# A change to a kernel

A Trainium2 kernel in raw Bass. Each change is traced through the code before it is run; then its result is given, and at the end why.

## The inputs

From the reference program:

~~~python
D_MODEL = 1024
BATCH = 1
SEQ = 512
DEPTH = 1
D_MIX = D_MODEL
D_ATTN = D_MIX // 2
D_LRU = D_MIX - D_ATTN
HEAD_DIM = 64
N_ATTN_HEADS = D_ATTN // HEAD_DIM
N_LRU_BLOCKS = 8
LRU_BLOCK = D_LRU // N_LRU_BLOCKS
CONV_WIDTH = 4
LRU_C = 8.0
Q_BLOCK = 128
N_GROUPS = 4
EXPERTS_PER_GROUP = 4
N_EXPERTS = N_GROUPS * EXPERTS_PER_GROUP
TOP_K_IN_GROUP = 2
D_EXPERT = D_MODEL // 2
LN_EPS = 1e-5
RMS_EPS = 1e-6
NEG_INF = -1e30
DEEPNORM_ALPHA = (2.0 * DEPTH) ** 0.25
DEEPNORM_BETA = (8.0 * DEPTH) ** -0.25
D_IN = 3 * D_ATTN + N_ATTN_HEADS + 2 * D_LRU
_first_inputs = first_inputs
_narrow_inputs = first_inputs
DEPTH_2 = 2
GRID_W = 64
N_MEM = 256
NA_HEADS = 6
NA_KH = 8
NA_KW = 16
DIL_PAIRS = ((128, 1), (512, 4), (2048, 16))
DIL_HEADS_PER_GROUP = 2
DIL_HEADS = 6
MEM_HEADS = 4
D_A = 384
D_B = 384
D_B_OUT = 128
D_M = 256
N_BRANCH = 3
D_IN_2 = 3 * D_A + 3 * D_B + D_M + N_BRANCH * D_MODEL
D_FF = 2816
CONV_W = 3
NEG_INF_2 = -1e30
_drawn_inputs = setup_inputs
def setup_inputs(seed=0):
    out = dict(first_inputs(seed))
    for name, value in second_inputs(seed + 1).items():
        if name != "x":
            out[name + "_2"] = value
    return out
def setup_inputs(seed=0):
    import zlib
    import numpy as np
    out = dict(_drawn_inputs(seed))
    spreads = {}
    factors = {'mem_norm_g_2': 8.0,
     'g_pre_mix_2': 4.793,
     'b_gate_2': 7.853,
     'g_post_mix_2': 5.947,
     'g_pre_ffn_2': 4.384,
     'conv_b_2': 8.0,
     'g_post_ffn_2': 6.268}
    for name, (base, spread) in spreads.items():
        noise = np.random.default_rng([zlib.crc32(name.encode()), seed]).standard_normal(out[name].shape)
        drawn = base * np.exp(spread * noise) if base else spread * noise
        out[name] = __import__('jax').numpy.asarray(drawn.astype(out[name].dtype))
    for name, factor in factors.items():
        out[name] = (out[name] * factor).astype(out[name].dtype)
    return out
~~~

## The kernel

This version passes the check below. Parts that the changes do not touch are left out, as marked.

~~~python
from contextlib import ExitStack
import numpy as np
import concourse.bass as bass
from concourse import mybir
F32 = mybir.dt.float32
U32 = mybir.dt.uint32
ALU = mybir.AluOpType
ACT = mybir.ActivationFunctionType
AX_X = mybir.AxisListType.X
P = 128
S = 512
D = 1024
KB = D // P
TT = S // P
DH = 64
D_ATTN = 512
HEADS = 8
CONV = 4
N_GROUPS, PER_GROUP = 4, 4
EXPERTS = N_GROUPS * PER_GROUP
# ... lines 21 to 30 left out
MEM_HEADS, N_MEM = 4, 256
D_A, D_B, D_M = 384, 384, 256
D_FF = 2816
FB = D_FF // P
MASKED = -1e30
# ... lines 36 to 53 stand in the diff
    "L": [(f"qk{m}", KB) for m in range(14)] + [("va3", 4 * KB), ("vb3", 2 * KB)]
    + [(f"km{m}", KB) for m in range(2)] + [("vm1", 2 * KB)]
    + [x for m in range(KB) for x in ((f"g0.{m}", KB), (f"ba{m}", 3), (f"g1.{m}", KB), (f"bb{m}", 1),
                                      (f"g2.{m}", KB), (f"bm{m}", 2))]
    + [(f"out{m}", KB) for m in range(KB)]
    + [(f"{n}{j}", KB) for j in range(FB) for n in ("a", "b")]
    + [(f"down{m}", FB) for m in range(KB)],
# ... lines 61 to 67 stand in the diff
    "O": [f"{n}{e}{i}" for e in range(2) for n, i in TILE_GROUPS],
    "B": [f"yt{m}" for m in range(KB)],
    "L": [f"qk{m}" for m in range(14)] + [f"va{t}" for t in range(TT)] + [f"vb{r}" for r in range(4)]
    + ["km0", "km1", "vm0", "vm1"]
    + [f"{n}{m}" for m in range(KB) for n in ("g0.", "ba", "g1.", "bb", "g2.", "bm")]
    + [f"out{m}" for m in range(KB)] + [f"{n}{j}" for j in range(FB) for n in ("a", "b")]
    + [f"down{m}" for m in range(KB)],
}
M_TRIPS = EXPERTS // TILES_PER_TRIP
TRIPS = {"A": 1, "M": M_TRIPS, "O": 0, "B": 1, "L": LAYERS}
ORDER = ["A", "M", "O", "B", "L"]
LAST_USE = {ph: [n for n, k in s for _ in range(k)] for ph, s in STREAM.items()}
CHUNKS = {ph: len(b) // PER_CHUNK for ph, b in LAST_USE.items()}
FIRST_CHUNK = {"A": 0, "M": CHUNKS["A"], "L": CHUNKS["A"] + M_TRIPS * CHUNKS["M"]}
N_CHUNKS = FIRST_CHUNK["L"] + LAYERS * CHUNKS["L"]
BLOCK0 = {}
for _ph, _s in STREAM.items():
    _n = 0
    BLOCK0[_ph] = {}
    for _name, _k in _s:
        BLOCK0[_ph].setdefault(_name, _n)
        _n += _k
BLOCK0["A"]["v0"] = BLOCK0["A"]["v3"]
BLOCK0["O"] = BLOCK0["M"]
BLOCK0["L"]["va0"], BLOCK0["L"]["vb0"], BLOCK0["L"]["vm0"] = (BLOCK0["L"][n] for n in ("va3", "vb3", "vm1"))
# ... lines 93 to 100 left out
ROUNDS = {ph: [(i, c, min(4, key_chunks(x[0], x[3]) - c)) for i, x in enumerate(tl)
               for c in range(0, key_chunks(x[0], x[3]), 4)] for ph, tl in TILES.items()}
ROUNDS_OF = {ph: [[j for j, x in enumerate(rs) if x[0] == i] for i in range(len(TILES[ph]))]
# ... lines 104 to 125 left out
class Signal:
    def __init__(self, sem, events, unit=1):
        self.sem, self.unit = sem, unit
        self.events = {ph: list(events.get(ph, [])) for ph in ORDER}
        self.index = {ph: {e: i for i, e in enumerate(v)} for ph, v in self.events.items()}
# ... lines 131 to 139 left out
    def by(self, ph, event):
        return self.sem, self.count(ph, self.index[ph.name][event] + 1)
    def before(self, ph, event):
        return self.sem, self.count(ph, self.index[ph.name][event])
    def on(self, ph, event):
        assert event in self.index[ph.name] and event not in self.seen[ph.name], event
        self.seen[ph.name].add(event)
        return self.sem, self.unit
    def done(self):
        for ph in ORDER:
            assert self.seen[ph] == set(self.events[ph]), (self.sem, ph)
def build(nc, weights, slots_in, slots_out, xT_in, memT_in, vec_in, lvec_in, small_in, route_w_in, route_b_in, na_bias_in,
          const_in, dil_in, out):
    with ExitStack() as ctx:
# ... lines 154 to 157 left out
        ring = sb("ring", [P, RING, PER_CHUNK * P])
# ... lines 159 to 162 left out
        ob = sb("ob", [P, 6, S])
# ... lines 164 to 172 left out
        ones = sb("ones", [P, P])
# ... lines 174 to 184 left out
        silu_c = sb("silu_c", [P, KB])
# ... lines 186 to 190 left out
        earlier = consts[:, 2 * P:3 * P]
# ... lines 192 to 215 left out
        ob_flat = ob[:, :, :].rearrange("p a b -> p (a b)")
# ... lines 217 to 228 left out
        zeros = ob[:, 0:2, :].rearrange("p a b -> p (a b)")
        xt = y[:, 0:2, :].rearrange("p a b -> p (a b)")
        xg = [y[:, 4 + 2 * i:6 + 2 * i, :].rearrange("p a (c q) -> p (a c) q", q=P) for i in range(2)]
        xg_flat = [y[:, 4 + 2 * i:6 + 2 * i, :] for i in range(2)]
        hid = [ob[:, i, :] for i in range(2)]
# ... lines 234 to 239 stand in the diff
        va = big[:, 15:19, :]
        vb = big[:, 19:21, :].rearrange("p a b -> p (a b)").rearrange("p (r n) -> p r n", r=4)
        vm = big[:, 21, :].rearrange("p (a b) -> p a b", a=2)
        oa, obb, om = ob[:, 0:3, :], ob[:, 3:4, :], ob[:, 4:6, :]
        ffa = [ob[:, i, :] for i in range(2)]
        ffb = [ob[:, 2 + i, :] for i in range(2)]
        ffg = [ob[:, 4 + i, :] for i in range(2)]
        def pb(name, n):
            return ctx.enter_context(nc.psum_tensor(name, [P, n, S], F32))
        lin = pb("lin", 2)
# ... lines 250 to 257 left out
        dve_step, act_step, pool_step = sem("dve_step"), sem("act_step"), sem("pool_step")
        chunk_in = [sem(f"chunk_in{s}") for s in range(RING)]
        bank_of = {ph: {g: i % 2 for i, g in enumerate(gs)} for ph, gs in LIN.items()}
        assert all(len(g) % 2 == 0 for g in LIN.values())
        lin_full = [Signal(sem(f"lin_full{b}"), {ph: g[b::2] for ph, g in LIN.items() if ph != "O"}) for b in range(2)]
        lin_free = [Signal(sem(f"lin_free{b}"), {ph: g[b::2] for ph, g in LIN.items() if ph != "O"}) for b in range(2)]
        o_full = [Signal(sem(f"spill_full{b}"), {"O": LIN["O"][b::2]}) for b in range(2)]
        o_free = [Signal(sem(f"spill_free{b}"), {"A": [("table", "trips")[b]], "O": LIN["O"][b::2]}) for b in range(2)]
# ... lines 266 to 268 left out
        signals = lin_full + lin_free + o_full + o_free
        def filled(ph, g):
            return (o_full if ph.name == "O" else lin_full)[bank_of[ph.name][g]]
        def emptied(ph, g):
            return (o_free if ph.name == "O" else lin_free)[bank_of[ph.name][g]]
        def signal(name, **events):
            s = Signal(sem(name), events)
            signals.append(s)
            return s
# ... lines 278 to 281 left out
        squares = signal("squares", A=each(["ln1", "mem"], 8) + each(["lru", "attn"], 4) + each(["ln2", "ln3"], 8),
                         B=each(["ln4"], 8), L=each(LS, 8))
        mean_full = signal("mean_full", A=NA_, B=["ln4"])
        centred = signal("centred", A=each(NA_, 8), B=each(["ln4"], 8))
        var_full = signal("var_full", A=["ln1", "mem", "lru", "attn", "ln2", "ln3"], B=["ln4"], L=LS)
        sd_ready = signal("sd_ready", A=["ln1", "mem", "lru", "attn", "ln2", "ln3"], B=["ln4"], L=LS)
        rstd_ready = signal("rstd_ready", A=["ln1", "mem", "lru", "attn", "ln2", "ln3"], B=["ln4"], L=LS)
        normed = signal("normed", A=each(["ln1", "mem"], 8) + each(["lru", "attn"], 4) + each(["ln2", "ln3"], 8),
                        B=each(["ln4"], 8), L=each(["pre_mix", "pre_ffn"], 8))
        affine = signal("affine", A=each(NA_, 8), B=each(["ln4"], 8))
# ... lines 292 to 297 stand in the diff
        score_step = signal("score_step", A=[(i, s) for i in tiles["A"] for s in range(3)],
                            L=[(i, s) for i in tiles["L"] for s in range({"na": 0, "dil": 2, "mem": 1}[TILES["L"][i][0]])])
        scored = signal("scored", **tiles)
        exp_done = signal("exp_done", **tiles)
        rden_ready = signal("rden_ready", **tiles)
        p_ready = signal("p_ready", **tiles)
        t_done = signal("t_done", **rounds)
        pt_ready = signal("pt_ready", **rounds)
        pv_done = signal("pv_done", **rounds)
        o_out = signal("o_out", **OUTS)
        nab_ready = signal("nab_ready", L=list(range(NA_HEADS)))
        f_step = signal("f_step", A=["abs", "exp", "ln", "ls", "cum", "neg"])
        sp_step = signal("sp_step", A=["neg", "abs", "exp", "ln", "sp", "c", "nc"])
        pad_done = signal("pad_done", A=[0])
        conv = signal("conv", A=[(m, s) for m in range(4) for s in range(CONV)])
        lru_act = signal("lru_act", A=[(s, m) for s in ("a", "th", "a2", "sqrt") for m in range(4)])
        lru_dve = signal("lru_dve", A=[(s, m) for s in ("u2", "igx", "u", "scan", "out") for m in range(4)])
        route_exp = signal("route_exp", A=[0])
        route_sub = signal("route_sub", A=[0])
        zeros_ready = signal("zeros_ready", A=[0])
        route_ready = signal("route_ready", A=["chosen", "slots"])
        picked_sum = signal("picked_sum", B=[(t, i) for t in range(TT) for i in range(2)])
        merge_step = signal("merge_step", L=list(range(KB)))
        merged = signal("merged", L=list(range(KB)))
        upd = signal("upd", L=each(["post_mix", "post_ffn"], 8))
        conv_c = signal("conv_c", L=[(n, j) for j in range(FB) for n in ("a", "b")])
        conv_l = signal("conv_l", L=[(n, j) for j in range(FB) for n in ("a", "b")])
        gelu_ready = signal("gelu_ready", L=list(range(FB)))
        ff_ready = signal("ff_ready", L=list(range(FB)))
        A, B = Phase("A"), Phase("B")
        def chunk_value(ph, c):
            n = FIRST_CHUNK.get(ph.name, 0) + c
            v = 16 * (n // RING + 1)
            if ph.name == "O":
                return c % TILE_CHUNKS, spill_in[c % TILE_CHUNKS], ph.reg * 32 + 16 * (c // TILE_CHUNKS + 1)
            if ph.reg is not None:
                assert CHUNKS[ph.name] % RING == 0
                v = ph.reg * (16 * CHUNKS[ph.name] // RING) + v
            return n % RING, chunk_in[n % RING], v
        block = ctx.enter_context(nc.Block())
        @block.sync
        def _(sp):
            def load(c):
# ... lines 341 to 347 stand in the diff
                load(c)
            with sp.Fori(0, M_TRIPS - 1) as g:
                ph = Phase("M", g)
                for c in range(CHUNKS["M"]):
                    used(ph, c)
                    n = FIRST_CHUNK["M"] + RING + c
                    sp.dma_start(ring[:, n % RING, :], weights[g * CHUNKS["M"] + n]).then_inc(chunk_in[n % RING], 16)
            def used_last(name, c):
                g = LAST_USE[name][(c + 1) * PER_CHUNK - 1]
                s = lin_full[bank_of[name][g]]
                sp.wait_ge(s.sem, s.count(Phase(name), (TRIPS[name] - 1) * len(s.events[name]) + s.index[name][g] + 1))
            for c in range(CHUNKS["M"] - RING):
                used_last("M", c)
                load(FIRST_CHUNK["M"] + (M_TRIPS - 1) * CHUNKS["M"] + RING + c)
            def spill_load(tile):
                e = sp.value_load(spill[0:1, bass.ds(tile, 1)], min_val=0, max_val=EXPERTS - 1)
                return lambda s: sp.dma_start(ring[:, s, :], weights[e * TILE_CHUNKS + (FIRST_CHUNK["M"] + s)]).then_inc(
                    spill_in[s], 16)
            for b in range(2):
                sp.wait_ge(*o_free[b].by(A, ("table", "trips")[b]))
            n_trips = sp.value_load(trips[0:1, 0:1], min_val=1, max_val=MAX_TRIPS)
            fetch = spill_load(0)
            first = FIRST_CHUNK["M"] + (M_TRIPS - 1) * CHUNKS["M"]
            for s in range(TILE_CHUNKS):
                used_last("M", [c for c in range(CHUNKS["M"]) if (first + c) % RING == s][-1])
                fetch(s)
            with sp.Fori(0, n_trips) as j:
                ph = Phase("O", j)
                for u in range(2):
                    fetch = spill_load(j * 2 + (u + 1))
                    for s in range(TILE_CHUNKS):
                        g = LAST_USE["M"][(u * TILE_CHUNKS + s + 1) * PER_CHUNK - 1]
                        sp.wait_ge(*filled(ph, g).by(ph, g))
                        fetch(s)
            for c in range(RING):
                n = FIRST_CHUNK["L"] + c
                if n % RING < TILE_CHUNKS:
                    sp.wait_ge(spill_in[n % RING], n_trips * 32 + 16)
                else:
                    used_last("M", [k for k in range(CHUNKS["M"]) if (first + k) % RING == n % RING][-1])
                load(n)
            with sp.Fori(0, LAYERS - 1) as l:
                ph = Phase("L", l)
                for c in range(CHUNKS["L"]):
                    used(ph, c)
                    n = FIRST_CHUNK["L"] + RING + c
                    sp.dma_start(ring[:, n % RING, :], weights[l * CHUNKS["L"] + n]).then_inc(chunk_in[n % RING], 16)
# ... lines 395 to 398 left out
        def _(pe):
            seen = set()
            def wblock(ph, n, width=P):
                c = n // PER_CHUNK
                slot, s, v = chunk_value(ph, c)
                if (ph.name, c) not in seen:
                    seen.add((ph.name, c))
                    pe.wait_ge(s, v)
                o = (n % PER_CHUNK) * P
                return ring[:, slot, o:o + width]
            def open_bank(ph, g):
                b = bank_of[ph.name][g]
# ... lines 411 to 414 left out
            def linear(ph, g, rhs, kb=KB, n=S, wait=None, first=None):
                acc = open_bank(ph, g)
                n0 = BLOCK0[ph.name][g]
                for k in range(kb):
                    w = wblock(ph, n0 + k)
                    if wait:
                        wait(k)
                    mm = pe.matmul(acc[:, 0:n], w, rhs(k), start=(k == 0), stop=(k == kb - 1))
                mm.then_inc(*lin_full[bank_of[ph.name][g]].on(ph, g))
            def tokens(ph, g, n0, lhs, n, wait=None):
                acc = open_bank(ph, g)
                for k in range(KB):
                    for b in range(0, n, P):
                        w = wblock(ph, n0 + k * (n // P) + b // P)
                    w = wblock(ph, n0 + k * (n // P), n)
                    mm = pe.matmul(acc[:, 0:n], lhs(k), w, start=(k == 0), stop=(k == KB - 1))
                mm.then_inc(*lin_full[bank_of[ph.name][g]].on(ph, g))
            def mean_sum(ph, st, src, wait):
                for k in range(KB):
                    wait(k)
                    mm = pe.matmul(sums[:, 0, :], ones_d[:, :], src[:, k, :], start=(k == 0), stop=(k == KB - 1))
                mm.then_inc(*mean_full.on(ph, st))
            def square_sum(ph, st, k, src, ones, n_k=KB, n=S):
                pe.wait_ge(*squares.by(ph, (st, k)))
                mm = pe.matmul(sums[:, 0, 0:n], ones[:, :], src, start=(k == 0), stop=(k == n_k - 1))
                if k == n_k - 1:
                    mm.then_inc(*var_full.on(ph, st))
            def attention(ph, q_of, k_of, v_of, extra=None):
                name = ph.name
                tl, rs = TILES[name], ROUNDS[name]
                def qk(i):
                    kind, hp, half, t = tl[i]
                    lo = DH * half
# ... lines 448 to 453 left out
                    if kind == "dil":
                        for g in range(DIL_G):
# ... lines 456 to 458 left out
                            mm = pe.matmul(o, q, k, start=True, stop=True)
                    else:
                        n = key_chunks(kind, t) * P
                        mm = pe.matmul(score[:, i % 2, 0:n], q_of(kind)[lo:lo + DH, hp, t * P:(t + 1) * P],
                                       k_of(kind)[lo:lo + DH, hp, 0:n], start=True, stop=True)
                    mm.then_inc(*qk_done.on(ph, i))
                def turn(j):
# ... lines 466 to 470 left out
                    for c in range(n):
                        mm = pe.transpose(trans[:, 0, c * P:(c + 1) * P],
                                          probs[name][i % 3][:, (c0 + c) * P:(c0 + c + 1) * P], ident)
                    mm.then_inc(*t_done.on(ph, j))
                def pv(j):
                    i, c0, n = rs[j]
                    kind, hp, half, t = tl[i]
# ... lines 478 to 482 left out
                    lo = DH * half
                    for c in range(n):
                        mm = pe.matmul(attn[lo:lo + DH, o % 2, t * P:(t + 1) * P], v_of(kind, hp, half, t, c0 + c),
                                       probsT[name][j % 2][:, c * P:(c + 1) * P],
                                       start=(c0 + c == 0), stop=(c0 + c == total - 1))
                    mm.then_inc(*pv_done.on(ph, j))
# ... lines 489 to 504 left out
            for k in range(KB):
                square_sum(A, "ln1", k, y[:, k, :], ones_d)
            pe.wait_ge(*sd_ready.by(A, "ln1"))
            for k in range(KB):
# ... lines 509 to 521 stand in the diff
            acc = open_bank(A, "f")
            for k in range(KB):
                pe.wait_ge(*affine.by(A, ("ln1", k)))
                mm = pe.matmul(acc[0:HEADS, :], wf[:, k, :], h[:, k, :], start=(k == 0), stop=(k == KB - 1))
            mm.then_inc(*lin_full[bank_of["A"]["f"]].on(A, "f"))
            for n in ("xb", "gb", "q", "k"):
                for m in range(4):
# ... lines 529 to 540 stand in the diff
            pe.wait_ge(*f_step.by(A, "cum"))
            for t in range(TT):
                mm = pe.transpose(acc[:, t * HEADS:(t + 1) * HEADS], fl[:, t * P:(t + 1) * P], ident[0:HEADS, 0:HEADS])
            mm.then_inc(*lin_full[bank_of["A"]["cumT"]].on(A, "cumT"))
            def negcum(i):
                todo = [0, 1] if i == 0 else [i // TT + 1] if i % TT == 0 else []
                for hd in todo:
                    if hd < HEADS:
# ... lines 549 to 551 left out
                        pe.matmul(acc, ident[0:HEADS, hd:hd + 1].to_broadcast([HEADS, P]), ncum,
                                  start=True, stop=True).then_inc(*lin_full[bank_of["A"][f"nc{hd}"]].on(A, f"nc{hd}"))
            pe.wait_ge(*lin_free[bank_of["A"]["v2"]].by(A, "v2"))
            pe.wait_ge(*lin_free[bank_of["A"]["v3"]].by(A, "v3"))
            attention(A, lambda kind: qT, lambda kind: kT,
                      lambda kind, hp, half, t, c: v_tok[:, c, (2 * hp + half) * DH:(2 * hp + half + 1) * DH],
                      extra=negcum)
            for k in range(4):
                square_sum(A, "attn", k, h[:, k, :], ones, n_k=4)
# ... lines 561 to 569 left out
            for half in range(2):
                acc = open_bank(A, f"rt{half}")
                for t in range(2):
                    for k in range(KB):
                        if half == 0 and t == 0:
                            pe.wait_ge(*affine.by(A, ("ln3", k)))
                        tok = (2 * half + t) * P
                        mm = pe.matmul(acc[:, t * 20:(t + 1) * 20], h[:, k, tok:tok + P], wr[:, k, :],
                                       start=(k == 0), stop=(k == KB - 1))
                mm.then_inc(*lin_full[bank_of["A"][f"rt{half}"]].on(A, f"rt{half}"))
            acc = open_bank(A, "pos")
            pe.wait_ge(*route_ready.by(A, "chosen"))
            for t in range(TT + 1):
                for q in range(min(t + 1, TT)):
                    mm = pe.matmul(acc[:, t * EXPERTS:(t + 1) * EXPERTS], earlier if q == t else ones[:, :],
                                   rw(0)[:, q * EXPERTS:(q + 1) * EXPERTS], start=(q == 0), stop=(q == min(t, TT - 1)))
            mm.then_inc(*filled(A, "pos").on(A, "pos"))
            for t in range(TT):
                for i in range(2):
                    g = f"ut{t}.{i}"
                    acc = open_bank(A, g)
                    for c in range(4):
                        mm = pe.transpose(acc[:, c * P:(c + 1) * P], h[:, 4 * i + c, t * P:(t + 1) * P], ident)
                    mm.then_inc(*filled(A, g).on(A, g))
            def turn_rows(ph, g, i):
                acc = open_bank(ph, g)
                for c in range(4):
                    mm = pe.transpose(acc[:, c * P:(c + 1) * P], xt[:, (4 * i + c) * P:(4 * i + c + 1) * P], ident)
                mm.then_inc(*filled(ph, g).on(ph, g))
            def expert_tile(ph, e, rows):
                pe.wait_ge(*emptied(ph, f"up{e}").before(ph, f"up{e}"))
                for n in ("gate", "up"):
                    acc = open_bank(ph, f"{n}{e}")
                    n0 = BLOCK0[ph.name][f"{n}{e}"]
                    for m in range(EB):
                        for k in range(KB):
                            mm = pe.matmul(acc[:, m * P:(m + 1) * P], wblock(ph, n0 + m * KB + k), xg[e % 2][:, k, :],
# ... lines 607 to 616 stand in the diff
                        pe.wait_ge(*emptied(ph, f"up{e}").by(ph, f"up{e}"))
                    for k in range(EB):
                        mm = pe.matmul(acc, hid[e % 2][:, k * P:(k + 1) * P], wblock(ph, n0 + k * KB + 4 * i, 4 * P),
                                       start=(k == 0), stop=(k == EB - 1))
                    mm.then_inc(*filled(ph, g).on(ph, g))
            pe.wait_ge(xt_in, 16)
            for i in range(2):
                turn_rows(A, f"xt.{i}", i)
            with pe.Fori(0, M_TRIPS) as g:
                ph = Phase("M", g)
                for e in range(TILES_PER_TRIP):
                    expert_tile(ph, e, (xt_in, g * (16 * TILES_PER_TRIP) + 16 * (e + 2)))
# ... lines 629 to 636 stand in the diff
                for e in range(2):
                    expert_tile(ph, e, (xt_in_o, j * 32 + 16 * (e + 1)))
            for m in range(KB):
                acc = open_bank(B, f"yt{m}")
                for t in range(TT):
                    if m == 0:
                        pe.wait_ge(*picked_sum.by(B, (t, 1)))
                    mm = pe.transpose(acc[:, t * P:(t + 1) * P], picked[:, 2 * t + 1, m * P:(m + 1) * P], ident)
                mm.then_inc(*filled(B, f"yt{m}").on(B, f"yt{m}"))
# ... lines 646 to 649 left out
            with pe.Fori(0, LAYERS) as l:
# ... lines 651 to 656 left out
                for t in range(TT):
                    tokens(ph, f"va{t}", BLOCK0["L"]["va3"], lambda k: h[:, k, t * P:(t + 1) * P], 512)
                for r in range(4):
                    tokens(ph, f"vb{r}", BLOCK0["L"]["vb3"], lambda k: h[:, k, r::4], 256)
                for m in range(2):
                    linear(ph, f"km{m}", lambda k: mem[:, k, :], n=N_MEM)
                for t in range(2):
                    tokens(ph, f"vm{t}", BLOCK0["L"]["vm1"], lambda k: mem[:, k, t * P:(t + 1) * P], 256)
                pe.wait_ge(*lin_free[bank_of["L"]["vm0"]].by(ph, "vm0"))
                pe.wait_ge(*lin_free[bank_of["L"]["vm1"]].by(ph, "vm1"))
                def v_of(kind, hp, half, t, c):
                    lo = (2 * hp + half) * DH
# ... lines 669 to 697 left out
                for m in range(KB):
                    linear(ph, f"down{m}", lambda k: big[:, k, :], kb=FB,
# ... lines 700 to 705 left out
        def _(act):
            def full(ph, g):
                act.wait_ge(*filled(ph, g).by(ph, g))
                return lin[:, bank_of[ph.name][g], :], emptied(ph, g)
# ... lines 710 to 717 left out
            def attention(ph, extra=None, after=None):
                name = ph.name
                tl = TILES[name]
                def exp(i):
                    kind, hp, half, t = tl[i]
# ... lines 723 to 762 left out
            act.activation(silu_c[:, :], vec[:, VEC["c"]:VEC["c"] + KB], ACT.Silu).then_inc(act_step, 1)
# ... lines 764 to 784 left out
            for m in range(4):
                acc, free = full(A, f"xb{m}")
                act.copy(xbp[m][:, CONV - 1:], acc).then_inc(*free.on(A, f"xb{m}"))
            for m in range(4):
                acc, free = full(A, f"gb{m}")
                act.activation(gg[:, m, :], acc, ACT.Gelu_apprx_tanh).then_inc(*free.on(A, f"gb{m}"))
# ... lines 791 to 802 left out
            act.wait_ge(*lin_free[bank_of["A"]["r3"]].by(A, "r3"))
            act.wait_ge(*lin_free[bank_of["A"]["r2"]].by(A, "r2"))
# ... lines 805 to 857 left out
            act.dma_start(xt, slots_in[0:P, :]).then_inc(xt_in, 16)
            def expert_tile(ph, e, tile, x_sem, y_sem, stored):
                act.dma_start(xt, slots_in[bass.ds((tile + 1) * P, P), :]).then_inc(x_sem, 16)
                acc, free = full(ph, f"gate{e}")
                act.activation(sil[e % 2], acc, ACT.Silu).then_inc(*free.on(ph, f"gate{e}"))
                for i in range(2):
                    acc, free = full(ph, f"down{e}.{i}")
                    act.copy(yt[:, i, :], acc).then_inc(*free.on(ph, f"down{e}.{i}"))
                for i in range(2):
                    act.wait_ge(*emptied(ph, f"down{e}.{i}").by(ph, f"down{e}.{i}"))
# ... lines 868 to 870 left out
            act.wait_ge(*lin_full[bank_of["A"]["xt.1"]].by(A, "xt.1"))
            with act.Fori(0, M_TRIPS) as g:
                for e in range(TILES_PER_TRIP):
                    expert_tile(Phase("M", g), e, g * TILES_PER_TRIP + e, xt_in, yt_out,
                                g * (16 * TILES_PER_TRIP) + 16 * (e + 1))
# ... lines 876 to 888 left out
            with act.Fori(0, LAYERS) as l:
# ... lines 890 to 913 left out
                for m in range(KB):
                    for i, n in enumerate(("g0.", "g1.", "g2.")):
                        j = 3 * m + i
                        if j >= 2:
                            pm, pi = divmod(j - 2, 3)
                            g = f"{('ba', 'bb', 'bm')[pi]}{pm}"
                            act.wait_ge(*lin_free[bank_of["L"][g]].by(ph, g))
# ... lines 921 to 940 left out
                def gelu(j):
                    act.wait_ge(*lin_free[bank_of["L"][f"a{j}"]].by(ph, f"a{j}"))
# ... lines 943 to 947 left out
                for m in range(KB):
                    acc, free = full(ph, f"down{m}")
                    square(ph, "post_ffn", m, acc, h[:, m, :])
                    act.copy(y[:, m, :], acc).then_inc(*free.on(ph, f"down{m}"))
# ... lines 952 to 954 left out
        def _(dve):
# ... lines 956 to 960 left out
            def full(ph, g):
                dve.wait_ge(*filled(ph, g).by(ph, g))
                return lin[:, bank_of[ph.name][g], :], emptied(ph, g)
# ... lines 964 to 981 left out
            def residual(ph, st, src, g):
                root_inverse(ph, st)
                for k in range(KB):
                    dve.scalar_tensor_tensor(tmp[:, k % 2, :], src[:, k, :], lv(g, k), rstd[:, :], ALU.mult,
# ... lines 986 to 991 stand in the diff
                dve.tensor_tensor(mod[:, lo:lo + 16], acc[:, 0:16],
                                  vec[:, VEC["b_ada"] + lo:VEC["b_ada"] + lo + 16], ALU.add).then_inc(*free.on(A, f"ada{g}"))
                dve.wait_ge(*free.by(A, f"ada{g}"))
                dve.tensor_scalar(mod1[:, lo:lo + 16], mod[:, lo:lo + 16], 1.0, None, ALU.add).then_inc(*mod_ready.on(A, g))
            def attention(ph, extra=None):
# ... lines 997 to 1001 left out
                def scores(i):
                    kind, hp, half, t = tl[i]
# ... lines 1004 to 1007 left out
                    if kind == "fa":
                        hd = 2 * hp + half
                        dve.scalar_tensor_tensor(p[:, 0:n], gat[:, hd % 2, 0:n], cumq[:, t, hd:hd + 1], s[:, 0:n],
                                                 ALU.add, ALU.add).then_inc(*score_step.on(ph, (i, 0)))
                        dve.wait_ge(*score_step.by(ph, (i, 0)))
                        dve.tensor_tensor(p[:, n - P:n], p[:, n - P:n], causal, ALU.add).then_inc(*score_step.on(ph, (i, 1)))
# ... lines 1014 to 1017 left out
                    elif kind == "na":
                        hd = 2 * hp + half
                        lo = (2 * TT - 2 - 2 * t) * GRID_W
                        dve.tensor_tensor_reduce(p[:, 0:n], s, nab[:, hd % 2, lo:lo + S], -1.0, BIG, ALU.add, ALU.min,
                                                 nm).then_inc(*scored.on(ph, i))
                    elif kind == "dil":
                        dve.tensor_tensor_reduce(p[:, 0:S], score_flat[:, 0:S], dil[:, half, 3 - t:3 - t + S], -1.0, BIG,
                                                 ALU.add, ALU.min, nm).then_inc(*score_step.on(ph, (i, 0)))
                        dve.tensor_tensor_reduce(p[:, S:n], score_flat[:, S:n], dil[:, half, S + 3:], -1.0, BIG,
                                                 ALU.add, ALU.min, far).then_inc(*score_step.on(ph, (i, 1)))
# ... lines 1028 to 1040 left out
                for i in range(n + 2):
                    if i < n:
# ... lines 1043 to 1046 left out
                        if kind == "fa" and i % TT == 0:
                            hd = i // TT
                            dve.wait_ge(*lin_free[bank_of["A"][f"nc{hd}"]].by(A, f"nc{hd}"))
# ... lines 1050 to 1060 left out
            for dst, val in ((ones_d[:, :], 1.0 / D), (eps[:, 0:1], LN_EPS),
                             (eps[:, 1:2], RMS_EPS), (eps[:, 2:3], 1.0), (one_row, 1.0), (ones[:, :], 1.0)):
                step(dve.memset(dst, val))
            dve.wait_ge(vec_in_s, 16)
            lamv = vec[:, VEC["lam"]:VEC["lam"] + 4]
            dve.tensor_scalar(lam[:, 0, :], lamv, -1.0, None, ALU.mult).then_inc(*sp_step.on(A, "neg"))
            dve.wait_ge(*sp_step.by(A, "neg"))
# ... lines 1068 to 1073 stand in the diff
                                     ALU.add).then_inc(*sp_step.on(A, "sp"))
            dve.wait_ge(*sp_step.by(A, "sp"))
            dve.tensor_scalar(lam[:, 4, :], lam[:, 3, :], LRU_C, None, ALU.mult).then_inc(*sp_step.on(A, "c"))
            dve.tensor_scalar(lam[:, 5, :], lam[:, 3, :], -LRU_C, None, ALU.mult).then_inc(*sp_step.on(A, "nc"))
            rms_apply(A, "mem", lambda k: mem[:, k, :], lambda k: mem[:, k, :], lambda k: v_("mem_g", k), KB, N_MEM)
            ada(0)
# ... lines 1080 to 1085 left out
            dve.tensor_scalar(fl, acc[0:HEADS, :], v_("b_f")[0:HEADS, :], None, ALU.add).then_inc(*free.on(A, "f"))
# ... lines 1087 to 1092 left out
            dve.tensor_tensor_scan(fl, one_row, fl2, 0.0, ALU.mult, ALU.add).then_inc(*f_step.on(A, "cum"))
            dve.wait_ge(*f_step.by(A, "cum"))
            dve.tensor_scalar(ncum, fl, -1.0, None, ALU.mult).then_inc(*f_step.on(A, "neg"))
            for m in range(4):
                b = bank_of["A"][f"xb{m}"]
                dve.wait_ge(*lin_free[b].by(A, f"xb{m}"))
                dve.tensor_scalar(xc[:, m, :], xbp[m][:, 0:S], v_("conv_w", m), v_("conv_b", m), ALU.mult,
                                  ALU.add).then_inc(*conv.on(A, (m, 0)))
                for j in range(1, CONV):
# ... lines 1102 to 1107 stand in the diff
                                         ALU.mult).then_inc(*lru_dve.on(A, ("u2", m)))
            for m in range(4):
                dve.tensor_tensor(ig[:, m, :], ig[:, m, :], xc[:, m, :], ALU.mult).then_inc(*lru_dve.on(A, ("igx", m)))
            for m in range(4):
                dve.wait_ge(*lru_dve.by(A, ("igx", m)))
                dve.wait_ge(*lru_act.by(A, ("sqrt", m)))
                dve.tensor_tensor(ig[:, m, :], ig[:, m, :], r_[:, m, :], ALU.mult).then_inc(*lru_dve.on(A, ("u", m)))
            for m in range(4):
                dve.wait_ge(*lru_dve.by(A, ("u", m)))
                dve.tensor_tensor_scan(a2[:, m, :], a_[:, m, :], ig[:, m, :], 0.0, ALU.mult,
                                       ALU.add).then_inc(*lru_dve.on(A, ("scan", m)))
# ... lines 1119 to 1126 stand in the diff
            dve.wait_ge(*free.by(A, "cumT"))
            dve.wait_ge(zeros_out, 32)
            attention(A)
            rms_apply(A, "attn", lambda k: y[:, k, :], lambda k: y[:, k, :], lambda k: v_("g_attn", k), 4)
            for m in range(KB):
# ... lines 1132 to 1134 left out
                dve.scalar_tensor_tensor(x[:, m, :], x[:, m, :], ALPHA, tmp[:, m % 2, :], ALU.mult,
                                         ALU.add).then_inc(*x_new.on(A, ("mix", m)))
# ... lines 1137 to 1141 left out
            for half in range(2):
                acc, free = full(A, f"rt{half}")
                dve.tensor_tensor(rtv(0)[:, half * 40:half * 40 + 40], acc[:, 0:40],
                                  route_b[:, half * 40:half * 40 + 40], ALU.add).then_inc(*free.on(A, f"rt{half}"))
            for half in range(2):
                dve.wait_ge(*lin_free[bank_of["A"][f"rt{half}"]].by(A, f"rt{half}"))
# ... lines 1148 to 1156 left out
            step(dve.tensor_reduce(col(2), q4(1), AX_X, ALU.add))
# ... lines 1158 to 1160 left out
            for i in range(4):
                for lo, hi, op in ((0, i, ALU.is_gt), (i + 1, 4, ALU.is_ge)):
                    if hi > lo:
# ... lines 1164 to 1166 left out
                        step(dve.tensor_tensor(q4(5)[:, :, lo:hi], q4(5)[:, :, lo:hi], q4(6)[:, :, 0:w], ALU.add))
# ... lines 1168 to 1171 left out
            step(dve.tensor_reduce(col(2), q4(8), AX_X, ALU.add))
# ... lines 1173 to 1200 left out
            for k in range(2, TT):
                step(dve.scalar_tensor_tensor(row(6), counts, float(k * P), row(6), ALU.is_gt, ALU.add))
            step(dve.tensor_tensor_scan(row(7), ones[:, 0:EXPERTS], row(6), 0.0, ALU.mult, ALU.add))
            step(dve.tensor_tensor(row(8), row(7), row(6), ALU.subtract))
            step(dve.scalar_tensor_tensor(row(8), row(8), float(P), spill_slot, ALU.mult, ALU.add))
# ... lines 1206 to 1229 left out
            def expert_tile(ph, e):
                acc, free = full(ph, f"up{e}")
                dve.wait_ge(*emptied(ph, f"gate{e}").by(ph, f"gate{e}"))
                dve.tensor_tensor(hid[e % 2], sil[e % 2], acc, ALU.mult).then_inc(*free.on(ph, f"up{e}"))
# ... lines 1234 to 1241 left out
                    expert_tile(Phase("M", g), e)
# ... lines 1243 to 1246 left out
            for t in range(TT):
# ... lines 1248 to 1250 left out
                dve.scalar_tensor_tensor(b, b, weight[:, TT + t:TT + t + 1], a, ALU.mult,
                                         ALU.add).then_inc(*picked_sum.on(B, (t, 1)))
            for m in range(KB):
# ... lines 1254 to 1256 left out
                dve.scalar_tensor_tensor(x[:, m, :], x[:, m, :], ALPHA, tmp[:, m % 2, :], ALU.mult,
                                         ALU.add).then_inc(*x_new.on(B, ("ffn", m)))
# ... lines 1259 to 1262 left out
            with dve.Fori(0, LAYERS) as l:
# ... lines 1264 to 1267 left out
                for m in range(KB):
                    for i, n in enumerate(("ba", "bb", "bm")):
                        j = 3 * m + i
                        gn = f"g{i}.{m}"
                        dve.wait_ge(*lin_free[bank_of["L"][gn]].by(ph, gn))
# ... lines 1273 to 1276 left out
                        if i == 1:
                            dve.tensor_tensor(y[:, m, :], y[:, m, :], tmp[:, 0, :], ALU.add).then_inc(*merge_step.on(ph, m))
                    dve.wait_ge(*merge_step.by(ph, m))
                    dve.tensor_tensor(y[:, m, :], y[:, m, :], tmp[:, 1, :], ALU.add).then_inc(*merged.on(ph, m))
                residual(ph, "post_mix", h, "g_post_mix")
                rms_apply(ph, "pre_ffn", lambda k: h[:, k, :], lambda k: x[:, k, :], lambda k: lv("g_pre_ffn", k), KB)
                for j in range(FB):
                    for n, buf in (("a", ffa), ("b", ffb)):
# ... lines 1285 to 1288 left out
                        dve.scalar_tensor_tensor(t[:, 1:S], acc[:, 0:S - 1], lv("conv_w", f), t[:, 1:S], ALU.mult,
                                                 ALU.add).then_inc(*conv_l.on(ph, (n, j)))
                        dve.wait_ge(*conv_l.by(ph, (n, j)))
                        dve.scalar_tensor_tensor(t[:, 0:S - 1], acc[:, 1:S], lv("conv_w", 4 * FB + f), t[:, 0:S - 1],
                                                 ALU.mult, ALU.add).then_inc(*free.on(ph, f"{n}{j}"))
                    dve.wait_ge(*gelu_ready.by(ph, j))
                    dve.wait_ge(*lin_free[bank_of["L"][f"b{j}"]].by(ph, f"b{j}"))
# ... lines 1296 to 1298 left out
        def _(pool):
            def attention(ph, extra=None):
                for i, (kind, hp, half, t) in enumerate(TILES[ph.name]):
# ... lines 1302 to 1318 left out
            for t in range(TT):
                for i in range(2):
                    pool.wait_ge(*lin_free[bank_of["A"][f"ut{t}.{i}"]].by(A, f"ut{t}.{i}"))
# ... lines 1322 to 1335 left out
            with pool.Fori(0, LAYERS) as l:
                ph = Phase("L", l)
                def bias(hd):
                    b = nab[:, hd % 2, :].rearrange("p (a b) -> p a b", b=GRID_W)
                    pool.wait_ge(nab_s, l * (16 * NA_HEADS) + 16 * (hd + 1))
                    pool.tensor_tensor(b, b, window.unsqueeze(1).to_broadcast([P, NA_SLOTS, GRID_W]),
                                       ALU.add).then_inc(*nab_ready.on(ph, hd))
# ... lines 1343 to 1354 left out
def stationary(w):
    k, m = w.shape
    return w.reshape(k // P, P, m // P, P).transpose(2, 0, 1, 3).reshape(-1, P, P)
def moving(w):
    k, m = w.shape
    return w.reshape(k // P, P, m // P, P).transpose(0, 2, 1, 3).reshape(-1, P, P)
def by_feature(v):
    return np.ascontiguousarray(v.reshape(-1, P).T)
def weight_stream(i):
    w = i["w_in"][0]
    ada = i["w_ada"][0]
    ends = np.cumsum([D_ATTN, D_ATTN, D_ATTN, HEADS, D_ATTN, D_ATTN])
    q, k, v, _, xb, gb = np.split(w, ends[:-1], axis=1)
    def diagonal(g):
# ... lines 1369 to 1377 stand in the diff
    for l in range(LAYERS):
        w = i["w_in_2"][l]
        ends = np.cumsum([D_A] * 3 + [D_B] * 3 + [D_M] + [D] * 3)
        q_a, k_a, v_a, q_b, k_b, v_b, q_m, g0, g1, g2 = np.split(w, ends[:-1], axis=1)
        parts += [stationary(x) for x in (q_a, k_a, q_b, k_b, q_m)]
        parts += [moving(np.concatenate([v_a, v_b[:, :P]], axis=1)), moving(v_b[:, P:])]
        parts += [stationary(i["w_mem_kv_2"][l][:, :D_M]), moving(i["w_mem_kv_2"][l][:, D_M:])]
        cols = [stationary(x).reshape(KB, -1, P, P) for x in
                (g0, i["w_br_a_2"][l], g1, i["w_br_b_2"][l], g2, i["w_br_m_2"][l])]
        parts += [np.concatenate(cols, axis=1).reshape(-1, P, P), stationary(i["w_out_2"][l])]
        a, b = (stationary(x).reshape(FB, KB, P, P) for x in np.split(i["w_up_2"][l], 2, axis=1))
        parts += [np.stack([a, b], 1).reshape(-1, P, P), stationary(i["w_down_2"][l])]
    blocks = np.concatenate(parts, axis=0)
    assert blocks.shape[0] == N_CHUNKS * PER_CHUNK, (blocks.shape, N_CHUNKS)
    return np.ascontiguousarray(blocks.reshape(N_CHUNKS, PER_CHUNK, P, P).transpose(0, 2, 1, 3)).reshape(
        N_CHUNKS, P, PER_CHUNK * P)
# ... lines 1394 to 1398 left out
def dilated_bias():
# ... lines 1400 to 1402 left out
    for b in range(2):
        for g, (w, d) in enumerate(((128, 1), (512, 4), (2048, 16))):
# ... lines 1405 to 1418 left out
    both = np.concatenate([full[:, :, :, 1:], full[:, :, :, :-1]], axis=2)
    return np.ascontiguousarray(both).reshape(-1, P, NA_SLOTS * GRID_W)
def kernel(**inputs):
# ... lines 1422 to 1443 left out
    rows = np.concatenate([P * e, P * (EXPERTS - 1) - P * e, e])
    const = np.concatenate([np.eye(P, dtype=np.float32),
# ... lines 1446 to 1448 left out
                            np.tile(rows.astype(np.float32), (P, 1))], axis=1)
# ... lines 1450 to 1474 left out
~~~

## The check

Each version is built for the chip and then run in the instruction-level simulator with its race detector on. The run must end, and the outputs must be finite and agree with the reference within bounds. A version can fail by a data race, a semaphore race, a deadlock, NaN or inf, wrong values, a read of memory that it has not written, or a refusal by the build. The simulator fills memory that was never written with NaN and refuses most reads of bytes that still belong to an earlier tile. The race detector takes semaphore waits and drains, with what follows from them, as order. Queue order serves between TensorE's matmuls and transposes, except in the row-tile case below; on another engine it does not order a compute instruction's write after an earlier compute instruction's read, whatever the distance. It also counts as data races, when nothing orders them, two engines on one PSUM bank and 32-partition quadrant, reads included; two matmuls from different row tiles of one tiling mode into one bank and quadrant; and two Pool instructions in which different Q7 cores both read or both write the same 16 partitions, the cores being counted from each operand's start partition. A wait on an engine's compute instruction covers its earlier compute instructions. Most reads of SBUF or PSUM bytes last written under another tensor's name are refused, padding included.

## Change 1, to the kernel above

~~~diff
--- before.py
+++ after.py
@@ -36,18 +36,19 @@
 BIG = 3.0e38
 RING = 8
 PER_CHUNK = 16
-TILE_GROUPS = [("gate", ""), ("up", ""), ("xt", ".0"), ("xt", ".1"), ("down", ".0"), ("down", ".1")]
+TILE_GROUPS = [("gate", ""), ("up", ""), ("xt", ".0"), ("down", ".0"), ("xt", ".1"), ("down", ".1")]
 TILES_PER_TRIP = 4
 TILE_CHUNKS = 3 * EB * KB // PER_CHUNK
 MAX_SPILL = (2 * S - 1) // P
 MAX_TRIPS = (MAX_SPILL + 1) // 2
 SLOT_TILES = EXPERTS + 2 * MAX_TRIPS + 1
 STREAM = {
-    "A": [("ada0", 16 * KB)]
-    + [(f"{n}{m}", KB) for n in ("xb", "gb", "q", "k") for m in range(4)]
+    "A": [(("ada", 0, k), PER_CHUNK) for k in range(KB)]
+    + [(f"{n}{m}", KB) for n in ("xb", "gb") for m in range(4)]
+    + [x for i, (n, m) in enumerate((n, m) for n in ("q", "k") for m in (0, 2)) for x in
+       [(f"{n}{m}", KB), (f"{n}{m + 1}", KB)] + [(("ada", 1 + i // 2, 4 * (i % 2) + k), PER_CHUNK) for k in range(4)]]
     + [("v3", 4 * KB)]
     + [(f"{n}{m}", 1) for n in ("r", "i") for m in range(4)] + [("i3", 8)]
-    + [("ada1", 16 * KB), ("ada2", 16 * KB)]
     + [(f"out{m}", KB) for m in range(KB)],
     "M": [x for e in range(TILES_PER_TRIP)
           for x in ((f"gate{e}", EB * KB), (f"up{e}", EB * KB), (f"down{e}.1", EB * KB))],
@@ -61,7 +62,7 @@
 }
 LIN = {
     "A": ["ada0", "f"] + [f"{n}{m}" for n in ("xb", "gb", "q", "k", "v") for m in range(4)]
-    + [f"{n}{m}" for n in ("r", "i") for m in range(4)] + ["ada1", "ada2", "cumT"]
+    + ["ada1", "ada2"] + [f"{n}{m}" for n in ("r", "i") for m in range(4)] + ["cumT"]
     + [f"nc{h}" for h in range(HEADS)] + [f"out{m}" for m in range(KB)] + ["rt0", "rt1", "pos"]
     + [f"ut{t}.{i}" for t in range(TT) for i in range(2)] + ["xt.0", "xt.1"],
     "M": [f"{n}{e}{i}" for e in range(TILES_PER_TRIP) for n, i in TILE_GROUPS],
@@ -234,6 +235,7 @@
         yt = ob[:, 2:4, :]
         sil = [gat[:, 0, :], gat[:, 1, :]]
         picked = big[:, 0:16, :].rearrange("p (i a) b -> p i (a b)", i=2 * TT)
+        ada_sum = [b.rearrange("p a b -> p (a b)") for b in (ob[:, 2:6, :], ob[:, 2:6, :], y[:, 0:4, :])]
         qa, ka, qb, kb = big[:, 0:3, :], big[:, 3:6, :], big[:, 6:9, :], big[:, 9:12, :]
         qm = big[:, 12:14, :]
         kmT = big[:, 14, :].rearrange("p (a b) -> p a b", a=2)
@@ -292,6 +294,7 @@
         x_new = signal("x_new", A=[("mix", k) for k in range(8)], B=[("ffn", k) for k in range(8)],
                        L=each(["post_mix", "post_ffn"], 8))
         mod_ready = signal("mod_ready", A=[0, 1, 2])
+        ada_step = signal("ada_step", A=[(g, k) for g in range(3) for k in range(KB)])
         tiles = {ph: list(range(len(t))) for ph, t in TILES.items()}
         rounds = {ph: list(range(len(r))) for ph, r in ROUNDS.items()}
         qk_done = signal("qk_done", **tiles)
@@ -341,7 +344,10 @@
                 sp.dma_start(ring[:, c % RING, :], weights[c]).then_inc(chunk_in[c % RING], 16)
             def used(ph, c):
                 g = LAST_USE[ph.name][(c + 1) * PER_CHUNK - 1]
-                sp.wait_ge(*lin_full[bank_of[ph.name][g]].by(ph, g))
+                if g[0] == "ada":
+                    sp.wait_ge(*ada_step.by(ph, g[1:]))
+                else:
+                    sp.wait_ge(*lin_full[bank_of[ph.name][g]].by(ph, g))
             for c in range(CHUNKS["A"] + RING):
                 if c >= RING:
                     used(A, c - RING)
@@ -509,13 +515,9 @@
                 square_sum(A, "mem", k, mem_sq(k), ones_d, n=N_MEM)
             def ada(g):
                 acc = open_bank(A, f"ada{g}")
-                n0 = BLOCK0["A"][f"ada{g}"]
-                if g == 0:
-                    pe.wait_ge(act_step, 1)
+                pe.wait_ge(*ada_step.by(A, (g, KB - 1)))
                 for m in range(16):
-                    for k in range(KB):
-                        mm = pe.matmul(acc[:, m:m + 1], wblock(A, n0 + m * KB + k), silu_c[:, k:k + 1],
-                                       start=(k == 0), stop=(k == KB - 1))
+                    mm = pe.matmul(acc[:, m:m + 1], ada_sum[g][:, m * P:(m + 1) * P], ones[:, 0:1], start=True, stop=True)
                 mm.then_inc(*lin_full[bank_of["A"][f"ada{g}"]].on(A, f"ada{g}"))
             ada(0)
             pe.wait_ge(consts_in, 16 * 4)
@@ -529,12 +531,12 @@
                     linear(A, f"{n}{m}", lambda k: h[:, k, :])
             for t in range(TT):
                 tokens(A, f"v{t}", BLOCK0["A"]["v3"], lambda k: h[:, k, t * P:(t + 1) * P], 512)
+            ada(1)
+            ada(2)
             for n in ("r", "i"):
                 for m in range(4):
                     linear(A, f"{n}{m}", lambda k: xc[:, m, :], kb=1,
                            wait=lambda k: pe.wait_ge(*conv.by(A, (m, CONV - 1))))
-            ada(1)
-            ada(2)
             for k in range(4):
                 square_sum(A, "lru", k, h[:, k, :], ones, n_k=4)
             acc = open_bank(A, "cumT")
@@ -607,10 +609,9 @@
                                            start=(k == 0), stop=(k == KB - 1))
                     mm.then_inc(*filled(ph, f"{n}{e}").on(ph, f"{n}{e}"))
                 pe.wait_ge(*rows)
+                n0 = BLOCK0[ph.name][f"down{e}.1"]
                 for i in range(2):
                     turn_rows(ph, f"xt{e}.{i}", i)
-                n0 = BLOCK0[ph.name][f"down{e}.1"]
-                for i in range(2):
                     g = f"down{e}.{i}"
                     acc = open_bank(ph, g)
                     if i == 0:
@@ -629,8 +630,7 @@
             for b in range(2):
                 pe.wait_ge(*o_free[b].by(A, ("table", "trips")[b]))
             n_trips = pe.value_load(trips[0:1, 0:1], min_val=1, max_val=MAX_TRIPS)
-            for g in (f"down{TILES_PER_TRIP - 1}.{i}" for i in range(2)):
-                s = lin_free[bank_of["M"][g]]
+            for s in lin_free:
                 pe.wait_ge(s.sem, s.count(Phase("M"), M_TRIPS * len(s.events["M"])))
             with pe.Fori(0, n_trips) as j:
                 ph = Phase("O", j)
@@ -986,6 +986,18 @@
                                              ALU.mult).then_inc(*upd.on(ph, (st, k)))
                     dve.wait_ge(*upd.by(ph, (st, k)))
                     dve.tensor_tensor(x[:, k, :], x[:, k, :], tmp[:, k % 2, :], ALU.add).then_inc(*x_new.on(ph, (st, k)))
+            ada_chunks = {g[1:]: c for c, g in enumerate(LAST_USE["A"][::PER_CHUNK]) if g[0] == "ada"}
+            def ada_rows(g):
+                for k in range(KB):
+                    slot, s, v = chunk_value(A, ada_chunks[g, k])
+                    dve.wait_ge(s, v)
+                    w, c = ring[:, slot, :], silu_c[:, k:k + 1]
+                    if k == 0:
+                        dve.tensor_scalar(ada_sum[g], w, c, None, ALU.mult).then_inc(*ada_step.on(A, (g, k)))
+                    else:
+                        dve.wait_ge(*ada_step.by(A, (g, k - 1)))
+                        dve.scalar_tensor_tensor(ada_sum[g], w, c, ada_sum[g], ALU.mult,
+                                                 ALU.add).then_inc(*ada_step.on(A, (g, k)))
             def ada(g):
                 acc, free = full(A, f"ada{g}")
                 lo = 16 * g
@@ -1068,6 +1080,8 @@
             dve.tensor_tensor(lam[:, 1, :], lamv, lam[:, 0, :], ALU.max).then_inc(*sp_step.on(A, "abs"))
             dve.wait_ge(x_in, 16)
             centre(A, "ln1", x, h)
+            dve.wait_ge(act_step, 1)
+            ada_rows(0)
             scale_all(A, "ln1", h)
             dve.wait_ge(*sp_step.by(A, "ln"))
             dve.scalar_tensor_tensor(lam[:, 3, :], lam[:, 0, :], 0.0, lam[:, 3, :], ALU.max,
@@ -1102,6 +1116,10 @@
                     dve.wait_ge(*conv.by(A, (m, j - 1)))
                     dve.scalar_tensor_tensor(xc[:, m, :], xbp[m][:, j:j + S], v_("conv_w", 4 * j + m), xc[:, m, :],
                                              ALU.mult, ALU.add).then_inc(*conv.on(A, (m, j)))
+            for g in (1, 2):
+                ada_rows(g)
+            for g in (1, 2):
+                ada(g)
             for m in range(4):
                 dve.wait_ge(*lru_act.by(A, ("a2", m)))
                 dve.scalar_tensor_tensor(r_[:, m, :], a2[:, m, :], 1.0, r_[:, m, :], ALU.add,
@@ -1119,8 +1137,6 @@
             for m in range(4):
                 dve.wait_ge(*lru_dve.by(A, ("scan", m)))
                 dve.tensor_tensor(xc[:, m, :], a2[:, m, :], gg[:, m, :], ALU.mult).then_inc(*lru_dve.on(A, ("out", m)))
-            ada(1)
-            ada(2)
             rms_apply(A, "lru", lambda k: xc[:, k, :], lambda k: xc[:, k, :], lambda k: v_("g_lru", k), 4)
             acc, free = full(A, "cumT")
             dve.tensor_copy(cumq[:, :, :].rearrange("p a b -> p (a b)"), acc[:, 0:TT * HEADS]).then_inc(*free.on(A, "cumT"))
@@ -1369,9 +1385,15 @@
         out = np.zeros((4, P, P), np.float32)
         out[:, :DH, :DH], out[:, DH:, DH:] = g[0::2], g[1::2]
         return out
-    parts = [stationary(ada[:, :2048])] + [stationary(x) for x in (xb, gb, q, k)] + [moving(v)]
+    rows = [moving(ada[:, i * 2048:(i + 1) * 2048]) for i in range(3)]
+    parts = [rows[0]] + [stationary(x) for x in (xb, gb)]
+    for j, x in enumerate((q, k)):
+        x = stationary(x)
+        half = 2 * KB
+        parts += [x[:half], rows[1 + j][:4 * PER_CHUNK], x[half:], rows[1 + j][4 * PER_CHUNK:]]
+    parts += [moving(v)]
     parts += [diagonal(i["w_rg"][0]), diagonal(i["w_ig"][0]), np.zeros((8, P, P), np.float32)]
-    parts += [stationary(ada[:, 2048:]), stationary(i["w_out"][0])]
+    parts += [stationary(i["w_out"][0])]
     for e in range(EXPERTS):
         g, u = (stationary(i[n][0, e]).reshape(EB, KB, P, P) for n in ("w_e_gate", "w_e_up"))
         parts += [g.reshape(-1, P, P), u.reshape(-1, P, P), moving(i["w_e_down"][0, e])]
~~~

### Trace

1. The hunks in order.
- `TILE_GROUPS` becomes gate, up, xt.0, down.0, xt.1, down.1: lin banks in M and O.
- `STREAM["A"]`: ada weights become 24 one-chunk entries; ada1 and ada2 move between the q and k chunks.
- `LIN["A"]`: ada1, ada2 stand before r0.
- `ada_sum`: views of `ob[:, 2:6, :]` (twice) and `y[:, 0:4, :]`.
- `ada_step`: a new signal of 24 events.
- SP `used`: ada chunks are released by `ada_step`.
- PE `ada`: 16 matmuls of `ada_sum` against `ones[:, 0:1]`; ada(1), ada(2) move before r/i.
- PE `expert_tile`: turn and down interleaved; the wait before O runs over both `lin_free`.
- DVE: `ada_rows`; group 0 after `centre`, groups 1 and 2 after conv, then ada(1), ada(2) there instead of after the scan.
- `weight_stream`: host packing.

2. Chunk counts. Stream A is now 8 (ada0) + 4 (xb, gb) + 4×(1+4) + 2 (v) + 1 (r, i, filler) + 4 (out) = 39. Before it was 8+8+2+1+16+4 = 39. `FIRST_CHUNK["M"]` and the ring phases stay. Ada1 occupies chunks 13–16 and 18–21, ada2 23–26 and 28–31; q pairs are 12 and 17, k pairs 22 and 27. `ada_chunks` takes each chunk's first block and yields these numbers. For string names `g[0]` is one character, so `g[0] == "ada"` selects only the tuples.

3. Does the host packing match? `moving(ada[:, 2048i:...])` gives blocks ordered k, then 16 column blocks, so one chunk is one k with 2048 columns. `rows[1 + j][:4 * PER_CHUNK]` is k 0–3. `x[:2*KB]` of `stationary(q)` is m = 0, 1. This agrees with `STREAM` block by block.

4. Is the arithmetic the same? DVE forms `ada_sum[p, n]` as the sum over k of `w[k*128+p, n]*silu_c[p, k]`. The matmul with stationary `[128,128]` and moving `[128,1]` sums over p and puts column m*128+j at partition j of `acc[:, m]`, the old result. Each of the 16 matmuls is start and stop; the Trainium skill's PSUM page says that `first_mm` clears bits over the bank, not data, so earlier columns survive. `ones` was memset through `step` before `ada_rows(0)`; the PE wait on `ada_step (0, 7)` covers it.

5. Operand legality: `ring[:, slot, :]`, `ada_sum[g]` are [128, 2048] fp32 in SBUF; `silu_c[:, k:k+1]` is a [P,1] scalar; all start at partition 0. `silu_c` comes from ACT with `act_step`, and `dve.wait_ge(act_step, 1)` precedes it. The k=0 `tensor_scalar` writes all 2048 columns before k=1 reads them behind `ada_step.by(A, (g, 0))`. No unwritten byte is read here.

6. Ring hazards. Chunk 0: DVE waits `chunk_in[0]` ≥ 16, reads, increments `ada_step` to 1; SP's load(8) waits for `ada_step` ≥ 1. Chunk 13: slot 5, value 16*(13//8+1) = 32; load(13) waits `ada_step (0,5)`. Chunk 21 into slot 5 waits `ada_step (1,0)`, value 9. Chunk 31: slot 7, value 64, loaded after (2,0) from chunk 23. Each slot's next DMA follows the previous reader, so no two loads share an in-flight semaphore. Released.

7. Could the longer chain deadlock? PE needs chunk 17 for q2: load(17) waits on xb3. Chunk 22 waits `ada_step (1,1)`; DVE reaches that after conv, which needs only xb through ACT copies. Chunk 30 waits for k1, whose chunk 22 is already loadable. Chunks 32, 33 (v) wait (2,1), (2,2). DVE's `ada_rows(2)` needs chunk 31, behind (2,0); then `ada(1)` waits for PE, which passes v and then ada(1). r0 needs ada1 emptied by DVE, already at that point. ACT's v evacuation lies in omitted lines; the printed DVE order leaves no place for it after conv. No cycle in the printed lines.

8. Bank parity. `LIN["A"]`: v3 is index 21, ada1 22 (bank 0), ada2 23 (bank 1), r0 24 (bank 0), i3 31, cumT 32. PE issues in that order and DVE empties ada1 then ada2. lin_free's increments alternate DVE then ACT, separated by the PE opening of the bank, so `free.by(A, "ada1")` cannot be met by r0's increment.

9. Reuse of `ada_sum`. Group 1 overwrites `ob[2:6]`: PE's ada(0) read it, and DVE's `ada(0)` took `full(A, "ada0")` before. Group 2 writes `y[0:4]`: PE read the ln1 squares there; `var_full`, then ACT's `sd_ready`, leads to the DVE scale, before. DVE's own earlier reads of `ob[2:6]` are covered by that `full(A, "ada0")`, since PE's ada(0) waits for `ada_step (0, 7)`. After use, DVE waits for `lin_full` of ada1 and ada2 before going on, so its later writes there follow the PE reads. ACT's later writes there follow r0, which PE issues after ada(2); PE matmuls complete in program order by the skill's TensorE page.

10. Does something live in `ob[2:6]` or `y[0:4]` at those times? `zeros` is `ob[0:2]`, disjoint. The definitions of `xbp`, `mem_sq`, `gg`, `one_row` and the slices of `ob_flat` are left out. If the four padded rows of `xbp` were packed they would be 4×515 = 2060 columns, more than the 2048 of `ob[2:6]`, so they would not fit beside `zeros`; that is no proof. This stays open, and no printed line shows an overlap.

11. The tile order. Banks per tile: gate 0, up 1, xt.0 0, down.0 1, xt.1 0, down.1 1. PE trip e=0: xt.0 after gate is emptied by ACT; down.0 after up is emptied by DVE, which also means `hid` is written; xt.1 after xt.0 is emptied; down.1 after ACT copies down.0. ACT only needs down.0 then down.1. If the omitted DVE lines take xt.0 then xt.1, nothing waits in a circle.

12. Is `xg` complete before the next gate? Both xt groups now use bank 0, and the next gate's opening follows xt.1's emptying there; the `up` `.before` wait covers down.1. For the first M tile, A's xt.0 is bank 0 and xt.1 bank 1, covered by those two waits. The inside of `open_bank` is omitted, but every group relies on that wait. Entering O, `for s in lin_free` waits 4×12 M events on both banks plus the base, including xt3.1. Naming only the down banks would now have covered bank 1 alone, so the edited wait closes this.

13. Overwriting `xt`: ACT's next `dma_start(xt, ...)` comes after it met down.1 full and emptied. xt.1 precedes down.1 on PE, so its transposes are complete. Weight release by `down{e}.1` remains last, since both halves read the same four k rows of chunks before that group ends. In B, `picked_sum` comes from DVE after its last xt copy, covering bank 0; bank 1's ACT copy is upstream of the stored rows.

14. Weighing: counts, values, ring release, bank order and the O entry close. The riskiest new access is `ada_rows` writing `ob[2:6]` and `y[0:4]`; reuse is closed by `full(A, f"ada{g}")` and by PE's new order, with aliases in omitted lines the only remaining doubt. Next would be a data race or wrong values through such an alias. The forecast is that the version passes.

Verdict before the run: it passes the check (chance of passing: 77 in 100).

### Result

The version passed the check.

## Why change 1 passed

A near version failed with a data race:

~~~text
PsumBankConflict: PSUM bank conflict (core 0): PE WRITE(lin) and the earlier DVE READ(lin) both use PSUM bank 0, partitions 0-31, and nothing orders them: the earlier instruction is DVE instruction #477 and engine PE is only synchronized with DVE instructions through #476.
Prior Instruction I-7604 : DVE TensorCopy wait:S[lin_full0]>=R[DVE_tmp_7601] out=[dt.float32@y_set+2560:[[4096, 128], [1, 512]]] in=[dt.float32@lin_set:[[1024, 128], [1, 512]]]  update:S[lin_free0]++1
[cut]
~~~

From that version to this one:

~~~diff
--- before.py
+++ after.py
@@ -631,6 +631,5 @@
                 pe.wait_ge(*o_free[b].by(A, ("table", "trips")[b]))
             n_trips = pe.value_load(trips[0:1, 0:1], min_val=1, max_val=MAX_TRIPS)
-            for g in (f"down{TILES_PER_TRIP - 1}.{i}" for i in range(2)):
-                s = lin_free[bank_of["M"][g]]
+            for s in lin_free:
                 pe.wait_ge(s.sem, s.count(Phase("M"), M_TRIPS * len(s.events["M"])))
             with pe.Fori(0, n_trips) as j:
~~~

The easiest place to break was the step from M into O. Bank parity comes from `bank_of`, position modulo 2. In the old `TILE_GROUPS` the two down groups sat at positions 4 and 5, banks 0 and 1. So the old loop over `down{TILES_PER_TRIP - 1}.{i}` waited for both `lin_free` semaphores. In the new order they sit at 3 and 5, both bank 1, while gate, xt.0 and xt.1 share bank 0.

O uses its own pair, `o_full` and `o_free`, whose events before O belong to phase A. Those do not order O's first gate matmul in bank 0 after M's last xt3.1 read.

The near version kept the old loop, so it waited twice for bank 1. Its message shows the consequence: a DVE TensorCopy that waits `lin_full0`, writes `y_set+2560` (plane 5 of `y`, the second half of `xg[0]`) and updates `lin_free0`, unordered with a PE write to bank 0. The PE write is likely that first O gate; its id is cut.

`for s in lin_free:` waits for 12 events per trip and bank, so xt3.1 is included. It also orders the read of `xg[0]` after that copy. The rule against two engines on one bank and quadrant is in the check and the Trainium skill's PSUM page.

The trace in hindsight. The forecast was right. Step 12 decided it: it saw that the down banks alone "would now have covered bank 1 alone", and the near version's message bears this out. Recounted: 39 chunks before and after; ada1 at index 22 and r0 at 24 in `LIN["A"]`; chunk 21 waiting for `ada_step` value 9; chunk 31 for slot 7 at value 64.

Steps 7 to 13 rested partly on left-out lines, among them the evacuation of v and r, the contents of `ob` and `y`, the inside of `open_bank`, the DVE xt copies, and the stored rows. The pass settles the doubt about aliases in step 10 for the simulator's race detector and values; the chip was not run.

To carry over. When groups that alternate between two PSUM banks are reordered, recompute the bank of each name used in a wait at a phase boundary, especially where the next phase counts on separate semaphores and so inherits no wait for the other bank.
